# Hymba layer: sliding-window sink attention, gated short convolution, gated per-layer embedding

A Trainium2 kernel in Tile, and a series of changes to it. Each change is traced through the code, then its result is given.

Activations lie feature-major in tiles of 128 features by 512 tokens, and every product with a weight matrix is three float32r matmuls over high and low parts. Weight blocks come in the order of the `jobs` list: each `next_job()` takes the next entry, loaded through `wraw` and split through `wsp`. `tc.manual_schedule` keeps TensorE in program order; `tick()`, called eight times per `gemm_tile`, inserts deferred closures (K and V finishing, attention steps, final norms) between its matmuls. K and V are computed first into four PSUM tiles, then the queries, then the convolution tiles with attention woven between, then the gates, `w_out`, the PLE projection and the PLE gate. Tile derives the waits of all engines from tile accesses and returns a slot when all accessors of its tile are done.

## The reference

~~~python
import jax, jax.numpy as jnp
from jax import lax
import numpy as np
D_MODEL = 2048
BATCH = 1
SEQ = 512
DEPTH = 1
PLE_DIM = 256
ATTN_WIDTH = D_MODEL // 2
CONV_WIDTH = D_MODEL - ATTN_WIDTH
HEAD_DIM = 64
N_Q_HEADS = ATTN_WIDTH // HEAD_DIM
N_KV_HEADS = 4
GQA_GROUP = N_Q_HEADS // N_KV_HEADS
KV_WIDTH = N_KV_HEADS * HEAD_DIM
WINDOW = 128
BLOCK = 128
ROT_DIM = HEAD_DIM // 4
ROPE_THETA = 500000.0
CONV_K = 3
CONV_GROUPS = 16
EPS = 1e-6
NEG_INF = -1e30
SEG_WIDTHS = (ATTN_WIDTH, KV_WIDTH, KV_WIDTH, ATTN_WIDTH,
              CONV_WIDTH, CONV_WIDTH, CONV_WIDTH, CONV_WIDTH)
IN_WIDTH = sum(SEG_WIDTHS)
SPLITS = [int(v) for v in np.cumsum(SEG_WIDTHS)[:-1]]
kernel_name = "hymba_swa_sink_shortconv_ple"
def rms_norm(x, gain):
    xf = x.astype(jnp.float32)
    y = xf * lax.rsqrt(jnp.mean(xf * xf, axis=-1, keepdims=True) + EPS)
    return (y * gain.astype(jnp.float32)).astype(x.dtype)
def partial_rope(x, pos):
    half = ROT_DIM // 2
    inv_freq = jnp.power(jnp.float32(ROPE_THETA), -jnp.arange(half, dtype=jnp.float32) * 2.0 / ROT_DIM)
    ang = pos.astype(jnp.float32)[:, None] * inv_freq[None, :]
    cos = jnp.cos(ang)[None, :, None, :]
    sin = jnp.sin(ang)[None, :, None, :]
    xr = x[..., :ROT_DIM].astype(jnp.float32)
    x1, x2 = xr[..., :half], xr[..., half:]
    rot = jnp.concatenate([x1 * cos - x2 * sin, x2 * cos + x1 * sin], axis=-1).astype(x.dtype)
    return jnp.concatenate([rot, x[..., ROT_DIM:]], axis=-1)
def sliding_window_attention(q, k, v, sinks):
    b, s = q.shape[0], q.shape[1]
    nb = s // BLOCK
    qb = q.reshape(b, nb, BLOCK, N_KV_HEADS, GQA_GROUP, HEAD_DIM)
    def band(t):
        tb = t.reshape(b, nb, BLOCK, N_KV_HEADS, HEAD_DIM)
        prev = jnp.pad(tb, ((0, 0), (1, 0), (0, 0), (0, 0), (0, 0)))[:, :-1]
        return jnp.concatenate([prev, tb], axis=2)
    kb, vb = band(k), band(v)
    scores = jnp.einsum('bnqhgd,bnkhd->bnhgqk', qb, kb,
                        preferred_element_type=jnp.float32) * (HEAD_DIM ** -0.5)
    q_pos = jnp.arange(nb)[:, None] * BLOCK + jnp.arange(BLOCK)[None, :]
    k_pos = jnp.arange(nb)[:, None] * BLOCK - BLOCK + jnp.arange(2 * BLOCK)[None, :]
    diff = q_pos[:, :, None] - k_pos[:, None, :]
    mask = (diff >= 0) & (diff < WINDOW) & (k_pos[:, None, :] >= 0)
    scores = jnp.where(mask[None, :, None, None], scores, NEG_INF)
    sink = sinks.astype(jnp.float32).reshape(N_KV_HEADS, GQA_GROUP)[None, None, :, :, None, None]
    m = jnp.maximum(jnp.max(scores, axis=-1, keepdims=True), sink)
    e = jnp.exp(scores - m)
    probs = e / (jnp.sum(e, axis=-1, keepdims=True) + jnp.exp(sink - m))
    out = jnp.einsum('bnhgqk,bnkhd->bnqhgd', probs.astype(v.dtype), vb)
    return out.reshape(b, s, N_Q_HEADS * HEAD_DIM)
def short_conv(u, w):
    return lax.conv_general_dilated(
        u, w[:, None, :].astype(u.dtype), window_strides=(1,),
        padding=[(CONV_K - 1, 0)], dimension_numbers=('NWC', 'WIO', 'NWC'),
        feature_group_count=u.shape[-1])
def setup_inputs(seed: int = 0) -> dict:
    key = jax.random.key(seed)
    ks = jax.random.split(key, 16)
    f32 = jnp.float32
    nrm = lambda k, shape, scale: jax.random.normal(k, shape, f32) * scale
    return {
        "x": nrm(ks[0], (BATCH, SEQ, D_MODEL), 1.0),
        "p": nrm(ks[1], (DEPTH, BATCH, SEQ, PLE_DIM), 1.0),
        "norm_gain": 1.0 + nrm(ks[2], (DEPTH, D_MODEL), 0.02),
        "w_in": nrm(ks[3], (DEPTH, D_MODEL, IN_WIDTH), D_MODEL ** -0.5),
        "q_norm_gain": 1.0 + nrm(ks[4], (DEPTH, HEAD_DIM), 0.02),
        "k_norm_gain": 1.0 + nrm(ks[5], (DEPTH, HEAD_DIM), 0.02),
        "attn_sinks": nrm(ks[6], (DEPTH, N_Q_HEADS), 0.5),
        "conv_w": nrm(ks[7], (DEPTH, CONV_K, CONV_WIDTH), CONV_K ** -0.5),
        "w_out": nrm(ks[8], (DEPTH, D_MODEL, D_MODEL), D_MODEL ** -0.5),
        "ple_gate_norm_gain": 1.0 + nrm(ks[9], (DEPTH, D_MODEL), 0.02),
        "w_ple_gate": nrm(ks[10], (DEPTH, D_MODEL, D_MODEL), D_MODEL ** -0.5),
        "b_ple_gate": nrm(ks[11], (DEPTH, D_MODEL), 0.01),
        "w_ple_proj": nrm(ks[12], (DEPTH, PLE_DIM, D_MODEL), PLE_DIM ** -0.5),
        "ple_norm_gain": 1.0 + nrm(ks[13], (DEPTH, D_MODEL), 0.02),
    }
def reference(x, p, norm_gain, w_in, q_norm_gain, k_norm_gain, attn_sinks, conv_w, w_out,
              ple_gate_norm_gain, w_ple_gate, b_ple_gate, w_ple_proj, ple_norm_gain):
    b, s = x.shape[0], x.shape[1]
    pos = jnp.arange(s)
    for i in range(DEPTH):
        h = rms_norm(x, norm_gain[i])
        z = h @ w_in[i]
        q, k, v, g_attn, c_b, c_c, c_h, g_conv = jnp.split(z, SPLITS, axis=-1)
        q = q.reshape(b, s, N_Q_HEADS, HEAD_DIM)
        k = k.reshape(b, s, N_KV_HEADS, HEAD_DIM)
        v = v.reshape(b, s, N_KV_HEADS, HEAD_DIM)
        q = partial_rope(rms_norm(q, q_norm_gain[i]), pos)
        k = partial_rope(rms_norm(k, k_norm_gain[i]), pos)
        y_attn = sliding_window_attention(q, k, v, attn_sinks[i]) * jax.nn.silu(g_attn)
        y_conv = c_b * short_conv(c_c * c_h, conv_w[i]) * jax.nn.silu(g_conv)
        mix = jnp.concatenate([y_attn, y_conv], axis=-1)
        x = x + mix @ w_out[i]
        gate = jax.nn.sigmoid(rms_norm(x, ple_gate_norm_gain[i]) @ w_ple_gate[i] + b_ple_gate[i])
        e = rms_norm(p[i] @ w_ple_proj[i], ple_norm_gain[i])
        x = x + gate * e
    return x
_drawn_inputs = setup_inputs
def setup_inputs(seed=0):
    import zlib
    import numpy as np
    out = dict(_drawn_inputs(seed))
    spreads = {}
    factors = {'norm_gain': 3.79,
     'q_norm_gain': 180.33,
     'k_norm_gain': 154.707,
     'attn_sinks': 200.0,
     'ple_gate_norm_gain': 200.0,
     'b_ple_gate': 200.0,
     'ple_norm_gain': 200.0}
    for name, (base, spread) in spreads.items():
        noise = np.random.default_rng([zlib.crc32(name.encode()), seed]).standard_normal(out[name].shape)
        drawn = base * np.exp(spread * noise) if base else spread * noise
        out[name] = __import__('jax').numpy.asarray(drawn.astype(out[name].dtype))
    for name, factor in factors.items():
        out[name] = (out[name] * factor).astype(out[name].dtype)
    return out
~~~

## The kernel

This version passes the check below.

~~~python
from contextlib import ExitStack
import numpy as np
import concourse.bass as bass
import concourse.tile as tile
from concourse import mybir
from concourse._compat import with_exitstack
F32 = mybir.dt.float32
F32R = mybir.dt.float32r
AF = mybir.ActivationFunctionType
ALU = mybir.AluOpType
P = 128
T = 512
D = 2048
KT = D // P
NB = T // P
HD = 64
NH = 16
NKV = 4
ROT = 16
EPS = 1e-6
NEG = -1e30
TQ, TK, TV, TGA, TCB, TCC, TCH, TGC = 0, 8, 10, 12, 20, 28, 36, 44
NIN = 52
def f32(ap):
    return ap.bitcast(F32)
@with_exitstack
def hymba_layer(ctx: ExitStack, tc: tile.TileContext, io):
    nc = tc.nc
    PSUM = bass.MemoryType.PSUM
    ctx.enter_context(tc.manual_schedule(engines={mybir.EngineType.PE}))
    const = ctx.enter_context(tc.tile_pool(name="const", bufs=1))
    big = ctx.enter_context(tc.tile_pool(name="big", bufs=64))
    wraw = ctx.enter_context(tc.tile_pool(name="wraw", bufs=3))
    wsp = ctx.enter_context(tc.tile_pool(name="wsp", bufs=2))
    ps_g = ctx.enter_context(tc.tile_pool(name="ps_g", bufs=2, space=PSUM))
    ps_s = ctx.enter_context(tc.tile_pool(name="ps_s", bufs=1, space=PSUM))
    ps_t = ctx.enter_context(tc.tile_pool(name="ps_t", bufs=2, space=PSUM))
    ps_o = ctx.enter_context(tc.tile_pool(name="ps_o", bufs=1, space=PSUM))
    ps_m = ctx.enter_context(tc.tile_pool(name="ps_m", bufs=1, space=PSUM))
    rowp = ctx.enter_context(tc.tile_pool(name="rowp", bufs=3))
    small = ctx.enter_context(tc.tile_pool(name="small", bufs=4))
    dram = ctx.enter_context(tc.tile_pool(name="dram", bufs=1, space=bass.MemoryType.DRAM))
    def cload(name, shape):
        t = const.tile(shape, F32, name=name)
        nc.gpsimd.dma_start(t, io[name])
        return t
    order = [TQ + i for i in range(8)]
    for i in range(8):
        order += [TCC + i, TCH + i, TCB + i]
    order += [TGA + i for i in range(8)] + [TGC + i for i in range(8)]
    jobs = [io["w_kv"][i] for i in range(8)]
    jobs += [io["w_in"][t, hf] for t in order for hf in range(2)]
    jobs += [io["w_out"][t, hf] for t in range(KT) for hf in range(2)]
    jobs += [io["w_ple_proj"][i] for i in range(4)]
    jobs += [io["w_ple_gate"][t, hf] for t in range(KT) for hf in range(2)]
    raws, splits = {}, {}
    RAW_AHEAD, SPLIT_AHEAD = 2, 1
    def want(i):
        for j in range(min(i + RAW_AHEAD + 1, len(jobs))):
            if j not in raws:
                raws[j] = wraw.tile([P, 8, P], F32, name="raw")
                nc.sync.dma_start(raws[j], jobs[j])
        for j in range(min(i + SPLIT_AHEAD + 1, len(jobs))):
            if j not in splits:
                wh = wsp.tile([P, 8, P], F32R, name="wh")
                wl = wsp.tile([P, 8, P], F32R, name="wl")
                nc.scalar.copy(wh, raws[j])
                nc.vector.tensor_tensor(wl, raws[j], f32(wh), op=ALU.subtract)
                splits[j] = (wh, wl)
        return splits[i]
    def split_tile(src, scale=None, name="s"):
        h = big.tile([P, T], F32R, tag="big", name=name + "h")
        l = big.tile([P, T], F32R, tag="big", name=name + "l")
        if scale is None:
            nc.scalar.copy(h, src)
            nc.vector.tensor_tensor(l, src, f32(h), op=ALU.subtract)
        else:
            nc.scalar.activation(h, src, AF.Copy, scale=scale)
            nc.vector.scalar_tensor_tensor(l, src, scale, f32(h), op0=ALU.mult, op1=ALU.subtract)
        return h, l
    later = []
    clock = [0]
    def at(when, fn):
        later.append((when, len(later), fn))
    def tick():
        clock[0] += 1
        for item in sorted(x for x in later if x[0] <= clock[0]):
            later.remove(item)
            item[2]()
    def flush():
        while later:
            tick()
    def mm3(ps, wh, wl, ah, al, first, last):
        nc.tensor.matmul(ps, wh, ah, start=first, stop=False)
        nc.tensor.matmul(ps, wh, al, start=False, stop=False)
        nc.tensor.matmul(ps, wl, ah, start=False, stop=last)
    job = [0]
    def next_job():
        job[0] += 1
        return want(job[0] - 1)
    def gemm_tile(acts):
        ps = ps_g.tile([P, T], F32, name="psg")
        for hf in range(2):
            wh, wl = next_job()
            for kk in range(8):
                k = hf * 8 + kk
                mm3(ps, wh[:, kk, :], wl[:, kk, :], *acts[k], k == 0, k == KT - 1)
                if kk % 2:
                    tick()
        return ps
    norm_g = const.tile([P, KT], F32, name="norm_gain")
    nc.scalar.dma_start(norm_g, io["norm_gain"])
    start = ExitStack()
    stage = start.enter_context(tc.tile_pool(name="stage", bufs=2))
    xt = []
    for k in range(KT):
        x_k = stage.tile([P, T], F32, name="x", bufs=6)
        nc.scalar.dma_start(x_k, io["x"][k])
        xt.append(x_k)
    ident = cload("ident", [P, P])
    gate_g = cload("ple_gate_norm_gain", [P, KT])
    gate_b = cload("b_ple_gate", [P, KT])
    ple_g = cload("ple_norm_gain", [P, KT])
    ind = cload("ind", [P, 2])
    qg, kg = cload("q_norm_gain", [P, 2]), cload("k_norm_gain", [P, 2])
    sink = cload("attn_sinks", [P, NH])
    convw = cload("conv_w", [P, 3, 8])
    half_neg = const.tile([P, 16], F32, name="half_neg")
    nc.gpsimd.memset(half_neg, -0.5)
    ones2 = const.tile([P, 2], F32, name="ones2")
    nc.gpsimd.memset(ones2, 1.0)
    nsink = const.tile([P, NH], F32, name="nsink")
    nc.vector.tensor_scalar(nsink, sink, -1.0, None, op0=ALU.mult)
    def rstd(src, n, width, out):
        ms = small.tile([P, 16], F32, name="ms")
        nc.vector.tensor_scalar(ms[:, :width], src, 1.0 / n, EPS, op0=ALU.mult, op1=ALU.add)
        nc.gpsimd.tensor_tensor(out, ms[:, :width], half_neg[:, :width], op=ALU.pow)
    def rstd_rows(acc, n, name):
        pm = ps_m.tile([P, T], F32, name="psm")
        for b in range(NB):
            nc.tensor.matmul(pm[:, 2 * b : 2 * b + 2], acc[:, b * P : (b + 1) * P], ones2, start=True, stop=True)
        r = const.tile([P, NB], F32, name="r_" + name)
        rstd(pm[:, 0 : 2 * NB : 2], n, NB, r)
        rb = big.tile([P, NB, P], F32, tag="big", name="rb")
        nc.vector.tensor_copy(rb, r.unsqueeze(2).broadcast_to([P, NB, P]))
        pb = ps_m.tile([P, T], F32, name="psm")
        for b in range(NB):
            nc.tensor.transpose(pb[:, b * P : (b + 1) * P], rb[:, b, :], ident)
        out = rowp.tile([P, T], F32, tag="rows", name="rows_" + name)
        nc.scalar.copy(out, pb)
        return r, out
    acc = stage.tile([P, T], F32, name="acc_x", bufs=1)
    hs = []
    kv_ps = [pool.tile([P, T], F32, name=nm) for pool, nm in ((ps_g, "psg"), (ps_t, "pst")) for _ in range(2)]
    for k in range(KT):
        if k % 2 == 0:
            wh, wl = next_job()
        hs.append(split_tile(xt[k], norm_g[:, k : k + 1], name="hs"))
        for t in range(4):
            b = (k % 2) * 4 + t
            mm3(kv_ps[t], wh[:, b, :], wl[:, b, :], *hs[k], k == 0, k == KT - 1)
        if k == 0:
            nc.scalar.activation(acc, xt[0], AF.Square)
        else:
            sq = stage.tile([P, T], F32, name="sq_x")
            nc.scalar.activation(sq, xt[k], AF.Square)
            nc.vector.tensor_tensor(acc, acc, sq, op=ALU.add)
    want(job[0])
    rx_tok, rx = rstd_rows(acc, D, "x")
    rx2 = rowp.tile([P, T], F32, tag="rows", name="rows_xx")
    nc.vector.tensor_tensor(rx2, rx, rx, op=ALU.mult)
    rx2_tok = const.tile([P, NB], F32, name="rx2_tok")
    nc.vector.tensor_tensor(rx2_tok, rx_tok, rx_tok, op=ALU.mult)
    start.close()
    mixraw = [None] * 16
    with ExitStack() as att:
        tab = att.enter_context(tc.tile_pool(name="tab", bufs=1))
        ap = att.enter_context(tc.tile_pool(name="ap", bufs=2))
        cw = att.enter_context(tc.tile_pool(name="cw", bufs=2))
        mask = tab.tile([P, 2 * P], F32, name="mask")
        nc.gpsimd.dma_start(mask, io["mask"])
        cos = tab.tile([P, T], F32, name="cos")
        sin = tab.tile([P, T], F32, name="sin")
        nc.gpsimd.dma_start(cos, io["cos"])
        nc.gpsimd.dma_start(sin, io["sin"])
        half = ROT // 2
        shuf = [i + half if i < half else i - half if i < ROT else i for i in range(32)]
        vv = tab.tile([P, NB, NKV, 2, HD], F32R, name="vv")
        nscale = tab.tile([P, NB, NH], F32, name="nscale")
        def squares(ps):
            sq = big.tile([P, T], F32, tag="big", name="sqh")
            nc.scalar.activation(sq, ps, AF.Square)
            return sq
        def head_scale(sq, out):
            pm = ps_m.tile([P, T], F32, name="psm")
            for b in range(NB):
                nc.tensor.matmul(pm[:, 2 * b : 2 * b + 2], sq[:, b * P : (b + 1) * P], ind, start=True, stop=True)
            ms = small.tile([P, NB, 2], F32, name="msh")
            sums = pm[:, : 2 * NB].rearrange("p (b h) -> p b h", h=2)
            nc.vector.tensor_tensor(ms, sums, rx2_tok.unsqueeze(2).broadcast_to([P, NB, 2]), op=ALU.mult)
            nc.vector.tensor_scalar(ms, ms, 1.0 / HD, EPS, op0=ALU.mult, op1=ALU.add)
            nc.gpsimd.tensor_tensor(ms, ms, half_neg[:, : 2 * NB].rearrange("p (b h) -> p b h", h=2), op=ALU.pow)
            nc.vector.tensor_tensor(out, ms, rx_tok.unsqueeze(2).broadcast_to([P, NB, 2]), op=ALU.mult)
        def rotate(ps, g):
            t1 = big.tile([P, T], F32, tag="big", name="rot")
            sh = cw.tile([P, T], F32, tag="cw", name="shf", bufs=4)
            nc.vector.stream_shuffle(sh, ps, shuf)
            nc.vector.scalar_tensor_tensor(t1, ps, g[:, 0:1], cos, op0=ALU.mult, op1=ALU.mult)
            nc.vector.scalar_tensor_tensor(sh, sh, g[:, 1:2], sin, op0=ALU.mult, op1=ALU.mult)
            nc.vector.tensor_tensor(t1, t1, sh, op=ALU.add)
            return t1
        khh, kll = [None] * NKV, [None] * NKV
        for t in range(2):
            ps = kv_ps[t]
            sq = squares(ps)
            kr = rotate(ps, kg)
            r = small.tile([P, NB, 2], F32, name="rk")
            def scale_k(sq=sq, r=r):
                head_scale(sq, r)
            def finish_k(t=t, kr=kr, r=r):
                rb = cw.tile([P, NB, 2, HD], F32, tag="cw", name="rkb", bufs=4)
                nc.vector.tensor_copy(rb, r.unsqueeze(3).broadcast_to([P, NB, 2, HD]))
                pb = ps_m.tile([P, T], F32, name="psm")
                for b in range(NB):
                    nc.tensor.transpose(pb[:, b * P : (b + 1) * P], rb[:, b].rearrange("p h d -> p (h d)"), ident)
                nc.vector.tensor_tensor(kr, kr, pb, op=ALU.mult)
                for hf in range(2):
                    j = 2 * t + hf
                    own, oth = slice(hf * HD, hf * HD + HD), slice((1 - hf) * HD, (1 - hf) * HD + HD)
                    khh[j] = big.tile([P, T], F32R, tag="big", name="khh")
                    kll[j] = big.tile([P, T], F32R, tag="big", name="kll")
                    nc.scalar.copy(khh[j][own], kr[own])
                    nc.scalar.copy(khh[j][oth], kr[own])
                    nc.vector.tensor_tensor(kll[j][own], kr[own], f32(khh[j][own]), op=ALU.subtract)
                    nc.vector.tensor_tensor(kll[j][oth], kr[own], f32(khh[j][own]), op=ALU.subtract)
            at(clock[0] + 1, scale_k)
            at(clock[0] + 6, finish_k)
        for t in range(2):
            vt = big.tile([P, T], F32, tag="big", name="vt")
            nc.vector.tensor_tensor(vt, kv_ps[2 + t], rx, op=ALU.mult)
            def finish_v(t=t, vt=vt):
                pb = ps_m.tile([P, T], F32, name="psm")
                for b in range(NB):
                    nc.tensor.transpose(pb[:, b * P : (b + 1) * P], vt[:, b * P : (b + 1) * P], ident)
                src = pb.rearrange("p (b j d) -> p b j d", b=NB, j=2)
                hi, lo = vv[:, :, 2 * t : 2 * t + 2, 0, :], vv[:, :, 2 * t : 2 * t + 2, 1, :]
                nc.scalar.copy(hi, src)
                nc.vector.tensor_tensor(lo, src, f32(hi), op=ALU.subtract)
            at(clock[0] + 2, finish_v)
        qst = [None] * NH
        def q_tile(t):
            ps = gemm_tile(hs)
            head_scale(squares(ps), nscale[:, :, 2 * t : 2 * t + 2])
            qr = rotate(ps, qg)
            for hf in range(2):
                own, oth = slice(hf * HD, hf * HD + HD), slice((1 - hf) * HD, (1 - hf) * HD + HD)
                st = big.tile([P, T], F32R, tag="big", name="qst")
                nc.scalar.copy(st[own], qr[own])
                nc.vector.tensor_tensor(st[oth], qr[own], f32(st[own]), op=ALU.subtract)
                qst[2 * t + hf] = st
        def q_scale(j):
            sl = nscale[:, :, 4 * j : 4 * j + 4]
            nc.vector.tensor_scalar(sl, sl, -(HD**-0.5), None, op0=ALU.mult)
        def attention(j, n, when):
            lo = 0 if n else P
            kw = 2 * P - lo
            cell = {}
            def scores():
                sc = ps_s.tile([P, 4, 2 * P], F32, name="pss")
                for r in range(4):
                    q = qst[4 * j + r][:, n * P : (n + 1) * P]
                    ks = slice(n * P + lo - P, (n + 1) * P)
                    nc.tensor.matmul(sc[:, r, lo:], q, khh[j][:, ks], start=True, stop=False)
                    nc.tensor.matmul(sc[:, r, lo:], q, kll[j][:, ks], start=False, stop=True)
                t = ap.tile([P, 4, 2 * P], F32, name="prob")
                negm = small.tile([P, 4], F32, name="negm")
                sums = small.tile([P, 4], F32, name="sums")
                sk = small.tile([P, 4], F32, name="sk")
                for r in range(4):
                    h = 4 * j + r
                    nc.vector.tensor_tensor_reduce(
                        t[:, r, lo:], sc[:, r, lo:], mask[:, lo:], nscale[:, n, h : h + 1], nsink[:, h : h + 1],
                        ALU.add, ALU.min, negm[:, r : r + 1],
                    )
                for r in range(4):
                    nc.scalar.activation(
                        t[:, r, lo:], t[:, r, lo:], AF.Exp, scale=-1.0, bias=negm[:, r : r + 1],
                        accum_out=sums[:, r : r + 1],
                    )
                nc.vector.tensor_tensor(sk, sink[:, 4 * j : 4 * j + 4], negm, op=ALU.add)
                nc.scalar.activation(sk, sk, AF.Exp)
                nc.vector.tensor_tensor(sums, sums, sk, op=ALU.add)
                nc.vector.reciprocal(sums, sums)
                for r in range(4):
                    nc.vector.tensor_scalar(t[:, r, lo:], t[:, r, lo:], sums[:, r : r + 1], None, op0=ALU.mult)
                cell["t"] = t
            def turn():
                cell["pt"] = []
                for kt in range(lo // P, 2):
                    pt_ = ps_t.tile([P, T], F32, name="pst")
                    for r in range(4):
                        nc.tensor.transpose(
                            pt_[:, r * P : (r + 1) * P], cell["t"][:, r, kt * P : (kt + 1) * P], ident
                        )
                    h = ap.tile([P, T], F32R, name="pth_a", bufs=2)
                    l = ap.tile([P, T], F32R, name="ptl_a", bufs=2)
                    nc.scalar.copy(h, pt_)
                    nc.vector.tensor_tensor(l, pt_, f32(h), op=ALU.subtract)
                    cell["pt"].append((n - 1 + kt, h, l))
            def values():
                po = ps_o.tile([P, 4, P], F32, name="pso")
                pts = cell["pt"]
                for i, (b, h, l) in enumerate(pts):
                    w = vv[:, b, j].rearrange("p s d -> p (s d)")
                    nc.tensor.matmul(po, w, h, start=i == 0, stop=False)
                    nc.tensor.matmul(po, w, l, start=False, stop=i == len(pts) - 1)
                up = cw.tile([P, 4, P], F32, tag="cw", name="up", bufs=4)
                nc.scalar.copy(up[HD:], po[HD:])
                for r in range(4):
                    m = 2 * j + r // 2
                    if mixraw[m] is None:
                        mixraw[m] = big.tile([P, T], F32, tag="big", name="attn")
                    hf = r % 2
                    nc.vector.tensor_tensor(
                        mixraw[m][hf * HD : (hf + 1) * HD, n * P : (n + 1) * P], po[:HD, r, :], up[HD:, r, :], op=ALU.add
                    )
            at(when, scores)
            at(when + 6, turn)
            at(when + 9, values)
        for t in range(8):
            q_tile(t)
            if t % 2:
                q_scale(t // 2)
        t0 = clock[0] + 4
        for u in range(NKV * NB):
            attention(u // NB, u % NB, t0 + 11 * u)
        for i in range(8):
            ps = gemm_tile(hs)
            zc = cw.tile([P, T], F32, tag="cw", name="zc", bufs=4)
            nc.vector.tensor_tensor(zc, ps, rx2, op=ALU.mult)
            ps = gemm_tile(hs)
            u = cw.tile([P, T + 2], F32, tag="u", name="u", bufs=2)
            nc.gpsimd.memset(u[:, 0:2], 0.0)
            nc.vector.tensor_tensor(u[:, 2:], ps, zc, op=ALU.mult)
            y = big.tile([P, T], F32, tag="big", name="yconv")
            nc.vector.tensor_scalar(y, u[:, 0:T], convw[:, 0, i : i + 1], None, op0=ALU.mult)
            for s in (1, 2):
                nc.vector.scalar_tensor_tensor(
                    y, u[:, s : s + T], convw[:, s, i : i + 1], y, op0=ALU.mult, op1=ALU.add
                )
            ps = gemm_tile(hs)
            nc.vector.tensor_tensor(y, ps, y, op=ALU.mult)
            nc.vector.tensor_tensor(y, y, rx, op=ALU.mult)
            mixraw[8 + i] = y
        flush()
        mix = []
        for i in range(16):
            ps = gemm_tile(hs)
            s = cw.tile([P, T], F32, tag="cw", name="gate", bufs=4)
            nc.vector.tensor_tensor(s, ps, rx, op=ALU.mult)
            nc.scalar.activation(s, s, AF.Silu)
            nc.vector.tensor_tensor(s, s, mixraw[i], op=ALU.mult)
            mix.append(split_tile(s, name="mix"))
    fin = ctx.enter_context(tc.tile_pool(name="fin", bufs=2))
    def add_square(total, src, first):
        if first:
            nc.scalar.activation(total, src, AF.Square)
        else:
            sq = fin.tile([P, T], F32, name="sq", bufs=1)
            nc.scalar.activation(sq, src, AF.Square)
            nc.vector.tensor_tensor(total, total, sq, op=ALU.add)
    sum_x2 = rowp.tile([P, T], F32, tag="rows", name="sum_x2")
    x2, x2s = [], []
    for i in range(KT):
        xr = fin.tile([P, T], F32, name="xr", bufs=1)
        nc.sync.dma_start(xr, io["x"][i])
        ps = gemm_tile(mix)
        x2.append(fin.tile([P, T], F32, name="x2", bufs=KT))
        nc.vector.tensor_tensor(x2[i], ps, xr, op=ALU.add)
        x2s.append(split_tile(x2[i], gate_g[:, i : i + 1], name="x2s"))
        add_square(sum_x2, x2[i], i == 0)
    pt = fin.tile([P, 2, T], F32, name="g", bufs=1)
    nc.sync.dma_start(pt, io["p"])
    pts = [split_tile(pt[:, k, :], name="pt") for k in range(2)]
    sum_e = rowp.tile([P, T], F32, tag="rows", name="sum_e")
    es = []
    for i in range(KT):
        if i % 4 == 0:
            wh, wl = next_job()
        ps = ps_g.tile([P, T], F32, name="psg")
        for k in range(2):
            b = (i % 4) * 2 + k
            mm3(ps, wh[:, b, :], wl[:, b, :], *pts[k], k == 0, k == 1)
        es.append(big.tile([P, T], F32, tag="big", name="e"))
        nc.scalar.copy(es[i], ps)
        add_square(sum_e, es[i], i == 0)
    rows = {}
    def norms():
        rows["x2"] = rstd_rows(sum_x2, D, "x2")[1]
        rows["e"] = rstd_rows(sum_e, D, "e")[1]
    at(clock[0] + 3, norms)
    for i in range(KT):
        ps = gemm_tile(x2s)
        nc.vector.scalar_tensor_tensor(
            es[i], es[i], ple_g[:, i : i + 1], rows["e"], op0=ALU.mult, op1=ALU.mult
        )
        g = fin.tile([P, 2, T], F32, name="g", bufs=1)[:, i % 2, :]
        parts = [slice(0, T)] if i < KT - 1 else [slice(0, T // 2), slice(T // 2, T)]
        for c in parts:
            nc.vector.tensor_tensor(g[:, c], ps[:, c], rows["x2"][:, c], op=ALU.mult)
            nc.scalar.activation(g[:, c], g[:, c], AF.Sigmoid, bias=gate_b[:, i : i + 1])
            nc.vector.tensor_tensor(g[:, c], g[:, c], es[i][:, c], op=ALU.mult)
            nc.vector.tensor_tensor(g[:, c], g[:, c], x2[i][:, c], op=ALU.add)
            nc.gpsimd.dma_start(io["out"][i][:, c], g[:, c])
def _layout(inputs):
    a = {k: np.asarray(v) for k, v in inputs.items()}
    def ktiles(w):
        k, n = w.shape
        w = w.reshape(2, k // 256, P, n // P, P).transpose(3, 0, 2, 1, 4)
        return np.ascontiguousarray(w).reshape(n // P, 2, P, k // 256, P)
    def cols(v):
        return np.ascontiguousarray(v.reshape(-1, P).T)
    half = ROT // 2
    partner = np.arange(HD)
    partner[:half], partner[half:ROT] = np.arange(half, ROT), np.arange(half)
    inv = np.power(500000.0, -np.arange(half) * 2.0 / ROT).astype(np.float32)
    ang = (np.arange(T, dtype=np.float32)[None, :] * inv[:, None]).astype(np.float64)
    cos, sin = np.ones((HD, T)), np.zeros((HD, T))
    cos[:half], cos[half:ROT] = np.cos(ang), np.cos(ang)
    sin[:half], sin[half:ROT] = -np.sin(ang), np.sin(ang)
    w_in = ktiles(a["w_in"][0])
    kv = w_in[[TK, TK + 1, TV, TV + 1]].reshape(4, 2, P, 4, 2, P).transpose(1, 3, 2, 4, 0, 5)
    qi, ki = np.arange(P)[:, None], np.arange(P)[None, :]
    wp = a["w_ple_proj"][0].reshape(2, P, 4, 4, P).transpose(2, 1, 3, 0, 4)
    return {
        "x": np.ascontiguousarray(a["x"][0].T).reshape(KT, P, T),
        "p": np.ascontiguousarray(a["p"][0, 0].T.reshape(2, P, T).transpose(1, 0, 2)),
        "w_in": w_in,
        "w_kv": np.ascontiguousarray(kv).reshape(8, P, 8, P),
        "w_out": ktiles(a["w_out"][0]),
        "w_ple_gate": ktiles(a["w_ple_gate"][0]),
        "w_ple_proj": np.ascontiguousarray(wp).reshape(4, P, 8, P),
        "norm_gain": cols(a["norm_gain"][0]),
        "ple_gate_norm_gain": cols(a["ple_gate_norm_gain"][0]),
        "b_ple_gate": cols(a["b_ple_gate"][0]),
        "ple_norm_gain": cols(a["ple_norm_gain"][0]),
        "q_norm_gain": np.stack([np.tile(a["q_norm_gain"][0], 2), np.tile(a["q_norm_gain"][0][partner], 2)], 1),
        "k_norm_gain": np.stack([np.tile(a["k_norm_gain"][0], 2), np.tile(a["k_norm_gain"][0][partner], 2)], 1),
        "attn_sinks": np.tile(a["attn_sinks"], (P, 1)),
        "conv_w": np.ascontiguousarray(a["conv_w"][0].reshape(3, 8, P).transpose(2, 0, 1)),
        "cos": np.tile(cos, (2, 1)).astype(np.float32),
        "sin": np.tile(sin, (2, 1)).astype(np.float32),
        "mask": np.concatenate([np.where(ki > qi, 0.0, NEG), np.where(ki <= qi, 0.0, NEG)], 1).astype(np.float32),
        "ident": np.eye(P, dtype=np.float32),
        "ind": (np.arange(P)[:, None] // HD == np.arange(2)[None, :]).astype(np.float32),
    }
def build(arrays):
    import concourse.bacc as bacc
    nc = bacc.Bacc("TRN2", target_bir_lowering=False, num_devices=1)
    io = {
        n: nc.dram_tensor(f"in_{n}", v.shape, mybir.dt.from_np(v.dtype), kind="ExternalInput").ap()
        for n, v in arrays.items()
    }
    io["out"] = nc.dram_tensor("out_t", (KT, P, T), F32, kind="ExternalOutput").ap()
    with tile.TileContext(nc) as tc:
        hymba_layer(tc, io)
    return nc
def kernel(**inputs):
    from concourse.bass_utils import run_bass_kernel_spmd
    arrays = _layout(inputs)
    nc = build(arrays)
    r = run_bass_kernel_spmd(nc, [{f"in_{n}": v for n, v in arrays.items()}], core_ids=[0])
    out = r.results[0]["out_t"].reshape(D, T)
    return np.ascontiguousarray(out.T).reshape(1, T, D)
~~~

## The check

Each version is built for the chip and then run in the instruction-level simulator with its race detector on. The run must end, and the outputs must be finite and agree with the reference within bounds. A version can fail by a data race (a PSUM bank conflict among them), a semaphore race, a deadlock, NaN or inf, wrong values, a read of memory that it has not written, or a refusal by the build. The simulator fills memory that was never written with NaN and refuses most reads of bytes that still belong to an earlier tile. Tile gives a tile its slot at its first write; tiles of one tag take their slots in the order in which the code first writes them, while other ready work may be reordered; a deadlock over slots is found when the kernel is built.

## Change 1, to the kernel above

~~~diff
--- before.py
+++ after.py
@@ -187,11 +187,9 @@
         shuf = [i + half if i < half else i - half if i < ROT else i for i in range(32)]
         vv = tab.tile([P, NB, NKV, 2, HD], F32R, name="vv")
         nscale = tab.tile([P, NB, NH], F32, name="nscale")
-        def squares(ps):
-            sq = big.tile([P, T], F32, tag="big", name="sqh")
+        def head_scale(ps, out):
+            sq = cw.tile([P, T], F32, tag="cw", name="sqh", bufs=4)
             nc.scalar.activation(sq, ps, AF.Square)
-            return sq
-        def head_scale(sq, out):
             pm = ps_m.tile([P, T], F32, name="psm")
             for b in range(NB):
                 nc.tensor.matmul(pm[:, 2 * b : 2 * b + 2], sq[:, b * P : (b + 1) * P], ind, start=True, stop=True)
@@ -202,7 +200,7 @@
             nc.gpsimd.tensor_tensor(ms, ms, half_neg[:, : 2 * NB].rearrange("p (b h) -> p b h", h=2), op=ALU.pow)
             nc.vector.tensor_tensor(out, ms, rx_tok.unsqueeze(2).broadcast_to([P, NB, 2]), op=ALU.mult)
         def rotate(ps, g):
-            t1 = big.tile([P, T], F32, tag="big", name="rot")
+            t1 = cw.tile([P, T], F32, tag="cw", name="rot", bufs=4)
             sh = cw.tile([P, T], F32, tag="cw", name="shf", bufs=4)
             nc.vector.stream_shuffle(sh, ps, shuf)
             nc.vector.scalar_tensor_tensor(t1, ps, g[:, 0:1], cos, op0=ALU.mult, op1=ALU.mult)
@@ -212,11 +210,10 @@
         khh, kll = [None] * NKV, [None] * NKV
         for t in range(2):
             ps = kv_ps[t]
-            sq = squares(ps)
             kr = rotate(ps, kg)
             r = small.tile([P, NB, 2], F32, name="rk")
-            def scale_k(sq=sq, r=r):
-                head_scale(sq, r)
+            def scale_k(ps=ps, r=r):
+                head_scale(ps, r)
             def finish_k(t=t, kr=kr, r=r):
                 rb = cw.tile([P, NB, 2, HD], F32, tag="cw", name="rkb", bufs=4)
                 nc.vector.tensor_copy(rb, r.unsqueeze(3).broadcast_to([P, NB, 2, HD]))
@@ -250,7 +247,7 @@
         qst = [None] * NH
         def q_tile(t):
             ps = gemm_tile(hs)
-            head_scale(squares(ps), nscale[:, :, 2 * t : 2 * t + 2])
+            head_scale(ps, nscale[:, :, 2 * t : 2 * t + 2])
             qr = rotate(ps, qg)
             for hf in range(2):
                 own, oth = slice(hf * HD, hf * HD + HD), slice((1 - hf) * HD, (1 - hf) * HD + HD)
~~~

The change folds `squares` into `head_scale`, so the K squares are taken inside the deferred `scale_k`, and it moves `sqh` and `rot` from the `big` tag to the four-slot `cw` tag. Two things are to be checked: whether `kv_ps[t]` stays unreplaced in `ps_g` until the deferred Square reads it, and whether `cw` frees slots for `sqh` and `rkb` while each `rot` waits for `finish_k`.

`kv_ps[0]` and `kv_ps[1]` hold both `psg` slots of `ps_g`. The `psg` of `q_tile(0)` is a third tile, and its matmuls for `k` 0 and 1 precede the `scale_k` closures in TensorE order. A slot returns only when all accessors of its tile are done, and the Square is an accessor of `kv_ps[t]`, bound by `ps=ps`. ScalarE needs only the finished K sums and a `cw` slot for it, so the Square runs first and the query tile takes the bank afterwards.

First writes to `cw` go `shf`, `rot`, `shf`, `rot`: four slots. Each `shf` ends at the add closing `rotate`, which needs no later matmul, so the two `sqh` take those two slots while both `rot` wait.

At tick 1 the `ind` matmuls read and free both `sqh`. At tick 6 the two `rkb` use those slots, and the `khh` and `kll` writes then free each `rot`. Later `sqh`, `shf` and `rot` tiles all end inside their own `q_tile`.

Verdict: it passes the check.

Result: the version passed the check.

## Change 2, to the kernel above

~~~diff
--- before.py
+++ after.py
@@ -250,7 +250,12 @@
         qst = [None] * NH
         def q_tile(t):
             ps = gemm_tile(hs)
-            head_scale(squares(ps), nscale[:, :, 2 * t : 2 * t + 2])
+            sq = squares(ps)
+            def scale_q():
+                head_scale(sq, nscale[:, :, 2 * t : 2 * t + 2])
+                if t % 2:
+                    q_scale(t // 2)
+            at(clock[0] + 3, scale_q)
             qr = rotate(ps, qg)
             for hf in range(2):
                 own, oth = slice(hf * HD, hf * HD + HD), slice((1 - hf) * HD, (1 - hf) * HD + HD)
@@ -329,9 +334,7 @@
             at(when + 9, values)
         for t in range(8):
             q_tile(t)
-            if t % 2:
-                q_scale(t // 2)
-        t0 = clock[0] + 4
+        t0 = clock[0] + 6
         for u in range(NKV * NB):
             attention(u // NB, u % NB, t0 + 11 * u)
         for i in range(8):
~~~

The change defers each query tile's `head_scale` and `q_scale` into a `scale_q` closure run three ticks later, and starts the attention units two ticks later. Two things are to be checked: whether every `nscale` column is written by `head_scale` and then scaled by `q_scale` before `scores` reads it, and whether each `scale_q` call uses its own tile's `sq` and `t`.

`q_tile(t)` ends its `gemm_tile` at clock 8(t+1), so `scale_q` runs at ticks 11, 19 and so on to 67 for `t` 7. It calls `head_scale` for columns `2 * t : 2 * t + 2` and, for odd `t`, `q_scale(t // 2)` for four columns, whose other two were written eight ticks earlier by tile `t - 1`. With clock 64 after the eight tiles, `t0` is 70, and the first `scores` reads `nscale` there. Every write and scaling is therefore traced ahead of every read, and Tile orders them by those accesses.

`sq` and `t` are locals of one `q_tile` call, each set once, so each closure keeps its own pair.

The Square still reads `ps` at once, so no `psg` slot waits for the closure. `sqh` stays in `big` three ticks longer. There `hs` holds 32 slots, `khh` and `kll` 8 and `qst` at most 16; the remaining 8 of the 64 cover `sqh` and `rot`. `yconv` starts only after tick 67.

Verdict: it passes the check.

Result: the version passed the check.

## Change 3, to the kernel above

~~~diff
--- before.py
+++ after.py
@@ -37,7 +37,7 @@
     ps_t = ctx.enter_context(tc.tile_pool(name="ps_t", bufs=2, space=PSUM))
     ps_o = ctx.enter_context(tc.tile_pool(name="ps_o", bufs=1, space=PSUM))
     ps_m = ctx.enter_context(tc.tile_pool(name="ps_m", bufs=1, space=PSUM))
-    rowp = ctx.enter_context(tc.tile_pool(name="rowp", bufs=3))
+    rowp = ctx.enter_context(tc.tile_pool(name="rowp", bufs=4))
     small = ctx.enter_context(tc.tile_pool(name="small", bufs=4))
     dram = ctx.enter_context(tc.tile_pool(name="dram", bufs=1, space=bass.MemoryType.DRAM))
     def cload(name, shape):
@@ -50,8 +50,9 @@
     order += [TGA + i for i in range(8)] + [TGC + i for i in range(8)]
     jobs = [io["w_kv"][i] for i in range(8)]
     jobs += [io["w_in"][t, hf] for t in order for hf in range(2)]
-    jobs += [io["w_out"][t, hf] for t in range(KT) for hf in range(2)]
-    jobs += [io["w_ple_proj"][i] for i in range(4)]
+    for t in range(KT):
+        jobs += [io["w_out"][t, hf] for hf in range(2)]
+        jobs += [io["w_ple_proj"][t // 4]] if t % 4 == 3 else []
     jobs += [io["w_ple_gate"][t, hf] for t in range(KT) for hf in range(2)]
     raws, splits = {}, {}
     RAW_AHEAD, SPLIT_AHEAD = 2, 1
~~~

The change raises `rowp` to four buffers and places one `w_ple_proj` job after every fourth `w_out` tile in the `jobs` list. Two things are to be checked: whether the order of `jobs` matches the order in which the loops call `next_job`, and whether a fourth `rowp` slot fits in SBUF beside the other pools.

Entries 0 to 7 of `jobs` are `w_kv`, and the 48 tiles of `order` fill 8 to 103. From 104 the new loop makes groups of nine: eight `w_out` halves and one `w_ple_proj` block, at 112, 121, 130 and 139. The consumers were not interleaved. The `w_out` loop calls `gemm_tile(mix)` 16 times, 32 `next_job` calls in a row, taking 104 to 135; the PLE loop then takes 136 to 139.

So output tile 4 multiplies `mix` by `w_ple_proj[0]` at entry 112 and then by `w_out[4, 0]` as its second half, and the later tiles are shifted too. The PLE loop gets `w_out[14, 1]`, both halves of `w_out[15]` and only last a true block, `w_ple_proj[3]`. Every block is `[P, 8, P]`, so the build accepts this.

A fourth `rowp` slot adds 2 KiB per partition. In the attention phase the pools come to about 207.4 KiB, inside the 208 KiB or so that the Trainium skill's SBUF page calls usable. What breaks is the values of `x2` and `es`, and so the output.

Verdict: it gives wrong values.

Result: the version gave wrong values.

~~~text
output 0 (1, 512, 2048): relative error 1.289e+00 (under 2e-2 is asked for); farthest at (0, 11, 1121): -1545.2161865234375 for 571.2024536132812
~~~

## Change 4, to the kernel above

~~~diff
--- before.py
+++ after.py
@@ -29,7 +29,7 @@
     PSUM = bass.MemoryType.PSUM
     ctx.enter_context(tc.manual_schedule(engines={mybir.EngineType.PE}))
     const = ctx.enter_context(tc.tile_pool(name="const", bufs=1))
-    big = ctx.enter_context(tc.tile_pool(name="big", bufs=64))
+    big = ctx.enter_context(tc.tile_pool(name="big", bufs=65))
     wraw = ctx.enter_context(tc.tile_pool(name="wraw", bufs=3))
     wsp = ctx.enter_context(tc.tile_pool(name="wsp", bufs=2))
     ps_g = ctx.enter_context(tc.tile_pool(name="ps_g", bufs=2, space=PSUM))
@@ -44,7 +44,8 @@
         t = const.tile(shape, F32, name=name)
         nc.gpsimd.dma_start(t, io[name])
         return t
-    order = [TQ + i for i in range(8)]
+    jobs = [io["w_ple_proj"][i] for i in range(4)]
+    order = [TK, TK + 1, TV, TV + 1] + [TQ + i for i in range(8)]
     for i in range(8):
         order += [TCC + i, TCH + i, TCB + i]
     order += [TGA + i for i in range(8)] + [TGC + i for i in range(8)]
~~~

The change gives `big` a sixty-fifth buffer, assigns the `w_ple_proj` blocks to `jobs` ahead of `order`, and puts the K and V tiles at the head of `order`. Two things are to be checked: whether the 65 slots of `big` fit in SBUF with the other pools, and whether the final `jobs` list gives each `next_job` call the weights its matmuls expect.

A `big` slot is 2 KiB per partition, so 65 take 130 KiB. Beside them during attention stand `wraw` and `wsp` with 28 KiB, `rowp` with 6, `tab`, `ap` and `cw` with about 41.3, and `const` and `small` with about 2.1. That is about 207.4 KiB, inside the 208 KiB or so that the Trainium skill's SBUF page gives as usable, so the pools fit.

The new `jobs = [io["w_ple_proj"][i] for i in range(4)]` is replaced by the later `jobs = [io["w_kv"][i] for i in range(8)]` and has no effect. The four tiles added to `order` do: they put eight K and V halves at entries 8 to 15. The list has 180 entries, and the loops make 8 + 96 + 32 + 4 + 32 = 172 calls.

After the eight `w_kv` blocks every call is eight entries off. Query tiles 0 to 3 multiply by the K and V weights, the PLE loop takes `w_out` tiles 12 and 13, and the gate loop starts at `w_out` tile 14. All blocks share one shape, so the kernel builds and computes a wrong output.

Verdict: it gives wrong values.

Result: the version gave wrong values.

~~~text
output 0 (1, 512, 2048): relative error 1.403e+00 (under 2e-2 is asked for); farthest at (0, 179, 608): 625.3801879882812 for -895.3885498046875
~~~

## Change 5, on top of change 1

~~~diff
--- before.py
+++ after.py
@@ -233,7 +233,7 @@
             at(clock[0] + 1, scale_k)
             at(clock[0] + 6, finish_k)
         for t in range(2):
-            vt = big.tile([P, T], F32, tag="big", name="vt")
+            vt = cw.tile([P, T], F32, tag="cw", name="vt", bufs=4)
             nc.vector.tensor_tensor(vt, kv_ps[2 + t], rx, op=ALU.mult)
             def finish_v(t=t, vt=vt):
                 pb = ps_m.tile([P, T], F32, name="psm")
~~~

The change moves the two `vt` tiles from the `big` tag to the four-slot `cw` tag, which already holds `shf`, `rot`, `sqh` and `rkb`. Two things are to be checked: whether each `vt` keeps its contents until the transposes of `finish_v`, and whether `sqh` can get a `cw` slot in `scale_k` without waiting for a release that comes later in TensorE order.

Each `vt` is written by VectorE and read only by the four transposes of `finish_v` at tick 2. It is bound by `vt=vt`, and its slot returns only after those reads, so its contents hold.

First writes to `cw` go `shf`, `rot`, `shf`, `rot`, `vt`, `vt`, `sqh`. The adds in `rotate` free the two `shf` slots, and the two `vt` take them. Four of four slots are now held by two `rot` and two `vt`, so the `sqh` of the first `scale_k` waits. A `vt` is freed by the transposes at tick 2, and a `rot` by `finish_k` after its transposes at tick 6.

TensorE keeps program order, and ahead of those transposes stand the six matmuls of `q_tile(0)` for `k` 0 and 1. They need a `psg` slot, and both are held by `kv_ps[0]` and `kv_ps[1]`. In the version it starts from, the Square reading `kv_ps[0]` lies inside `scale_k`, and it writes the waiting `sqh`. So `sqh` waits for the transposes, they for the query matmuls, those for `psg`, and `psg` for `sqh`. No member can move, and the weight splits stall behind them.

Verdict: it deadlocks.

Result: the version deadlocked.

~~~text
DeadlockException: Deadlock detected!
Tile u_2149 (needed by I-2150, InstMemset from kernel.py::340) is waiting for a slot of tag 'u' (without tag= or offset=, a tile's tag is its name) of pool 'cw' (bufs=2); all of that tag's slots are held by u_1538, u_1848.
Tile wh_645 (needed by I-647, InstTensorCopy from kernel.py::67) is waiting for a slot of tag 'wh' (without tag= or offset=, a tile's tag is its name) of pool 'wsp' (bufs=2); all of that tag's slots are held by wh_474, wh_518.
Tile raw_768 (needed by I-769, InstDMACopy from kernel.py::62) is waiting for a slot of tag 'raw' (without tag= or offset=, a tile's tag is its name) of pool 'wraw' (bufs=3); all of that tag's slots are held by raw_516, raw_643, raw_738.
[cut]
~~~

## Change 6, to the kernel above

~~~diff
--- before.py
+++ after.py
@@ -236,7 +236,7 @@
             at(clock[0] + 1, scale_k)
             at(clock[0] + 6, finish_k)
         for t in range(2):
-            vt = big.tile([P, T], F32, tag="big", name="vt")
+            vt = cw.tile([P, T], F32, tag="cw", name="vt", bufs=4)
             nc.vector.tensor_tensor(vt, kv_ps[2 + t], rx, op=ALU.mult)
             def finish_v(t=t, vt=vt):
                 pb = ps_m.tile([P, T], F32, name="psm")
~~~

The change moves the two `vt` tiles from the `big` tag to the four-slot `cw` tag, which `shf` and `rkb` share. Two things are to be checked: whether the `cw` slots come free in the order in which `shf`, `vt` and `rkb` are first written, given the TensorE order, and whether each `vt` keeps its contents until `finish_v` transposes it.

Tag `cw` has four slots, and its first writes here go `shf`, `shf`, `vt`, `vt`, then two `rkb` in `finish_k`. The first four tiles take the four slots without waiting. Each `shf` ends at the add closing `rotate`, VectorE work that needs only `kv_ps[t]` and tables. Those two slots are free for the two `rkb` at tick 6, whether or not a `vt` is still held.

In TensorE order the matmuls of `q_tile(0)` for `k` 0 and 1 come first and need the `psg` slot of `kv_ps[0]`. Its readers are `rotate` and the Square of `squares`, whose `sqh` lies in `big`; none of these waits for a `cw` slot that a later matmul must free. So the query matmuls start, and the ticks behind them follow.

Each `vt` has one writer and is read by four transposes in `finish_v` at tick 2, through the default `vt=vt`. Its slot returns only after those reads, and the `cw` pool closes after `flush()`. The `shf` of `q_tile(0)` is written after all eight ticks of its `gemm_tile`, when every transpose of `vt` and `rkb` is already ahead in TensorE order.

Verdict: it passes the check.

Result: the version passed the check.

## Change 7, to the kernel above

~~~diff
--- before.py
+++ after.py
@@ -329,9 +329,7 @@
             at(when + 9, values)
         for t in range(8):
             q_tile(t)
-            if t % 2:
-                q_scale(t // 2)
-        t0 = clock[0] + 4
+        t0 = clock[0] + 6
         for u in range(NKV * NB):
             attention(u // NB, u % NB, t0 + 11 * u)
         for i in range(8):
@@ -370,7 +368,25 @@
             nc.scalar.activation(sq, src, AF.Square)
             nc.vector.tensor_tensor(total, total, sq, op=ALU.add)
     sum_x2 = rowp.tile([P, T], F32, tag="rows", name="sum_x2")
-    x2, x2s = [], []
+    sum_e = rowp.tile([P, T], F32, tag="rows", name="sum_e")
+    x2, x2s, es, pts = [], [], [], []
+    def e_tile(i):
+        if i % 4 == 0:
+            cell["w"] = next_job()
+        wh, wl = cell["w"]
+        if not pts:
+            for k in range(2):
+                pt = big.tile([P, T], F32, tag="big", name="pt")
+                nc.scalar.dma_start(pt, io["p"][k])
+                pts.append(split_tile(pt, name="pts"))
+        ps = ps_t.tile([P, T], F32, name="pst")
+        for k in range(2):
+            b = (i % 4) * 2 + k
+            mm3(ps, wh[:, b, :], wl[:, b, :], *pts[k], k == 0, k == 1)
+        es.append(big.tile([P, T], F32, tag="big", name="e"))
+        nc.scalar.copy(es[i], ps)
+        add_square(sum_e, es[i], i == 0)
+    cell = {}
     for i in range(KT):
         xr = fin.tile([P, T], F32, name="xr", bufs=1)
         nc.sync.dma_start(xr, io["x"][i])
~~~

The change removes the `q_scale` calls after `q_tile`, moves `t0` two ticks later, and defines `e_tile` with `sum_e`, `es` and `pts` ahead of the `w_out` loop. Two things are to be checked: whether `nscale` carries the factor `-(HD**-0.5)` when `scores` reads it, and whether the PLE projection and `norms` use the `es`, `pts` and `sum_e` that were actually filled.

`head_scale` leaves in `nscale` the positive product of the two reciprocal norms. The factor `-(HD**-0.5)`, which is -1/8, came only from `q_scale`, and its only call is deleted. `scores` adds the mask, scales by `nscale`, takes `ALU.min` with `nsink`, and then applies Exp with `scale=-1.0` and bias `negm`: this needs negated scores.

With a positive scale a masked entry becomes about -1e30 times its `nscale` entry, and that is the minimum. The scores are far too small to alter -1e30 in fp32, so all masked entries of a row are equal: each gives exp(0) = 1, while every visible key and the sink give 0. For `n` of 1 or more, each row has 128 masked keys among its 256 and averages exactly their values. The result is finite but, in every row with a masked key, is attention over the forbidden keys. Starting at `t0` two ticks later does not restore the factor.

`e_tile` is never called. The later code rebinds `pts`, `sum_e` and `es`, fills those, and `norms` reads the rebound `sum_e`; the first `sum_e` is never written and takes no slot. That place holds, and the wrong attention reaches the output through `mix`.

Verdict: it gives wrong values.

Result: the version gave wrong values.

~~~text
output 0 (1, 512, 2048): relative error 1.642e-01 (under 2e-2 is asked for); farthest at (0, 327, 1944): 1.3022994995117188 for 782.1921997070312
~~~
